# Four mixing layers (RWKV, stick-breaking, sparse attention) with feed-forward blocks

A Trainium2 kernel in Tile, and a series of changes to it. Each change is traced through the code, then its result is given.

`trunk` runs four layers over 256 tokens of width 1024. Layers 0 and 3 mix with `rwkv`, layer 1 with `stick` and layer 2 with `dsa`, and each is followed by `ffn`. Engine calls go to queues of a `Plan`, which records them as operations with their predecessors; `plan.emit` then issues them to the engines under `tc.manual_schedule()`. SBUF tiles share slots through named groups such as `s0`, `s8` or `t`, and PSUM banks come from groups such as `ps` and `g`. The weights in `wts` arrive in pieces of 1024 columns, which `piece` returns as high and low parts and `mm3` multiplies in three terms, and each mixer adds its output to the residual `xt` through `out_half`.

## The inputs

The reference program's inputs, by name, type and shape:

~~~text
x: float32 [1, 256, 1024]
norm_mix: float32 [4, 1024]
norm_ffn: float32 [4, 1024]
ffn_w_gu: float32 [4, 1024, 5632]
ffn_w_down: float32 [4, 2816, 1024]
rw_mix: float32 [2, 6, 1024]
rw_w_rkv: float32 [2, 3, 1024, 1024]
rw_w0: float32 [2, 1024]
rw_w1: float32 [2, 1024, 64]
rw_w2: float32 [2, 64, 1024]
rw_a0: float32 [2, 1024]
rw_a1: float32 [2, 1024, 64]
rw_a2: float32 [2, 64, 1024]
rw_g1: float32 [2, 1024, 160]
rw_g2: float32 [2, 160, 1024]
rw_v0: float32 [1, 1024]
rw_v1: float32 [1, 1024, 32]
rw_v2: float32 [1, 32, 1024]
rw_k_k: float32 [2, 1024]
rw_k_a: float32 [2, 1024]
rw_r_k: float32 [2, 16, 64]
rw_ln_w: float32 [2, 1024]
rw_ln_b: float32 [2, 1024]
rw_w_out: float32 [2, 1024, 1024]
sb_w_qkv: float32 [1, 1024, 3072]
sb_w_out: float32 [1, 1024, 1024]
ds_w_in: float32 [1, 1024, 3656]
ds_q_norm: float32 [1, 64]
ds_k_norm: float32 [1, 64]
ds_w_out: float32 [1, 1024, 1024]
~~~

## The kernel

This version passes the check below. Parts that the changes do not touch are left out, as marked.

~~~python
import collections
import heapq
import math
from contextlib import ExitStack
import numpy as np
import concourse.bass as bass
import concourse.tile as tile
from concourse import mybir
from concourse._compat import with_exitstack
F32 = mybir.dt.float32
F32R = mybir.dt.float32r
BF16 = mybir.dt.bfloat16
AF = mybir.ActivationFunctionType
ALU = mybir.AluOpType
AX = mybir.AxisListType
PSUM = bass.MemoryType.PSUM
DRAM = bass.MemoryType.DRAM
P = 128
S = 256
D = 1024
NC = D // P
NF = 11
C = 64
NCH = S // C
HD = 64
NIDX = 8
NSEL = 64
GRAN = 2048
PIECE = 1024
RAWS = 4
TS = 12
XMS = 4
NEG = -1.0e30
DECAY = -math.exp(-0.5)
VECS = (
# ... lines 36 to 40 left out
VIDX = {n: i for i, n in enumerate(VECS)}
CONSTS = [("ident", 128), ("bones", 128), ("center", 128), ("mstrict", 64), ("mincl", 64),
          ("ntri", 128), ("nones", 128), ("msb", 128),
          ("rot", 128), ("dupi", 128), ("dupr", 128), ("cos", 256), ("sin", 256)]
COFF = {}
# ... lines 46 to 49 left out
NCONST = _o
CSPLIT = [0, COFF["ntri"][0], COFF["rot"][0], NCONST]
# ... lines 52 to 69 left out
    def covers(self, o):
        return self.mask is None and self.p0 <= o.p0 and self.p1 >= o.p1 and self.lo <= o.lo and self.hi >= o.hi
class Buf:
    def __init__(self, pool, shape, dtype, group, name, kind):
        self.pool, self.shape, self.dtype, self.group, self.name, self.kind = pool, list(shape), dtype, group, name, kind
        self.width = int(np.prod(shape[1:]))
        self.writes, self.reads, self.ops, self.roots = [], [], [], []
        self.real = self.slot = None
    def view(self):
        return View(self, (), 0, self.shape[0], np.arange(self.width).reshape(self.shape[1:]), self.dtype)
    def get(self):
        if self.real is None:
            kw = {} if self.slot is None else {"tag": self.slot, "bufs": 1}
            self.real = self.pool.tile(self.shape, self.dtype, name=self.name, **kw)
        return self.real
class View:
    def __init__(self, buf, steps, p0, p1, cols, dtype):
        self.buf, self.steps, self.p0, self.p1, self.cols, self.dtype = buf, steps, p0, p1, cols, dtype
    def _with(self, step, p0=None, p1=None, cols=None, dtype=None):
        return View(self.buf, self.steps + (step,), self.p0 if p0 is None else p0, self.p1 if p1 is None else p1,
                    self.cols if cols is None else cols, dtype or self.dtype)
# ... lines 91 to 98 left out
    def rearrange(self, pattern, **sizes):
        step = ("rearrange", pattern, sizes)
        if self.buf.kind == "dram":
            return self._with(step)
        def parse(text):
            side, group = [], None
            for tok in text.replace("(", " ( ").replace(")", " ) ").split():
                if tok == "(":
                    group = []
                elif tok == ")":
                    side, group = side + [group], None
                elif group is not None:
                    group.append(tok)
                else:
                    side.append([tok])
            return side
        left, right = map(parse, pattern.split("->"))
        dims = []
        for g, n in zip(left[1:], self.cols.shape):
            known = int(np.prod([sizes.get(t, 1) for t in g]))
            dims += [(t, sizes.get(t, n // known if len(g) > 1 else n)) for t in g]
        names = [t for t, _ in dims]
        c = self.cols.reshape([n for _, n in dims])
        c = c.transpose([names.index(t) for g in right[1:] for t in g])
        size = dict(dims)
        return self._with(step, cols=c.reshape([int(np.prod([size[t] for t in g])) for g in right[1:]]))
    def to_broadcast(self, shape):
        return self._with(("to_broadcast", list(shape)), cols=np.broadcast_to(self.cols, shape[1:]))
    def bitcast(self, dtype):
        return self._with(("bitcast", dtype), dtype=dtype)
# ... lines 129 to 138 left out
    def region(self):
        if self.buf.kind != "sbuf":
            return Region(0, 1, [0], 1)
        return Region(self.p0, self.p1, self.cols, self.buf.width)
    @property
    def size(self):
        return int(self.cols.size) if self.buf.kind != "dram" else 0
class Op:
    def __init__(self, eng):
        self.eng, self.instrs, self.cost, self.table, self.cols = eng, [], 0.0, None, 0.0
        self.preds, self.succs, self.alts, self.warmer, self.parts = set(), [], {}, False, False
        self.bufs, self.method = [], None
class Queue:
    def __init__(self, plan, name):
        self.plan, self.name = plan, name
    def __getattr__(self, method):
        return lambda *args, **kw: self.plan.record(self.name, method, args, kw)
TABLES = {AF.Ln: "natural_log_exp_and_others", AF.Exp: "natural_log_exp_and_others", AF.Sigmoid: "sigmoid_and_others",
          AF.Tanh: "sigmoid_and_others", AF.Silu: "silu_and_others"}
ALTS = {("any", "copy"): [("scalar", "copy"), ("vector", "tensor_copy")],
        ("any", "tensor_tensor"): [("vector", "tensor_tensor"), ("gpsimd", "tensor_tensor")],
        ("any", "memset"): [("gpsimd", "memset"), ("vector", "memset")]}
WINDOW, BUSY = 3413.0, 3300.0
WARMERS = 2
ROW = 3
GAP = 1100.0
RESERVES = (1, 2, 3, 4, 5, 6)
FREE = ("raw", "xm")
BIAS = {"vector": 2.0}
ALPHA, MARGIN = 4.0, 2000.0
SWITCH = 0.0
FULL, PART, TINY, TRANS = 218.0, 81.0, 30.0, 109.0
LATENCY = {"tensor": 200, "scalar": 130, "vector": 130, "gpsimd": 110, "sync": 2000}
# ... lines 172 to 200 left out
def _columns(method, out, ins):
    w, x = ins[:2]
    if method == "transpose":
        return x.size
    if w.dtype != F32:
        return x.size
    return 4 * x.size * (w.p1 - w.p0) / P * min(1.0, w.size / P) if w.size > 32 else 0.0
class Plan:
    def __init__(self):
        self.ops, self.bufs, self.unit_op, self.groups = [], [], None, {}
    def queue(self, name):
        return Queue(self, name)
    def tile(self, pool, shape, dtype, group, name, kind="sbuf"):
        b = Buf(pool, shape, dtype, group, name, kind)
        self.bufs.append(b)
        return b.view()
    def unit(self):
        plan = self
        class Unit:
            def __enter__(self):
                plan.unit_op = Op("tensor")
            def __exit__(self, *_):
                op, plan.unit_op = plan.unit_op, None
                plan._add(op)
        return Unit()
    def _add(self, op):
        op.preds.discard(op)
        op.idx = len(self.ops)
        self.ops.append(op)
# ... lines 230 to 256 left out
    def _access(self, op, v, write):
# ... lines 258 to 277 left out
        b.ops.append(op)
    def after(self, op, preds):
        op.preds |= set(preds)
    def _prepare(self, counts):
# ... lines 282 to 331 left out
        def push(o):
            for e in o.alts or (o.eng,):
                heapq.heappush(pending[e], (o.at, o.idx, o))
# ... lines 335 to 350 left out
        def take(want):
            for b, k in want:
                del slots[b.group][k]
                b.slot = f"{b.group}_{k}"
# ... lines 355 to 361 left out
        def wake(g, at):
            again, blocked[g] = blocked[g], []
            for w in again:
                if w.start is None:
                    w.at = max(w.at, at)
                    push(w)
        def filled(t):
            while recent and recent[0][0] <= t - WINDOW:
                recent.popleft()
            return sum(c * min(1.0, (e - t + WINDOW) / d) for e, d, c in recent)
# ... lines 372 to 388 left out
        def sooner(o, e, t):
            c = o.alts[e][1] if o.alts else o.cost
            for at, _, q in pending[e]:
                if at < t + c and q.start is None and q.rank > o.rank + MARGIN and t + c - at > ALPHA * (at - t):
                    return True
            return False
# ... lines 395 to 503 left out
    def _lat(o, s):
        if o.eng == s.eng:
            return 0.0 if not o.instrs or o.eng in ("tensor", "sync") else 100.0
        if o.eng == "sync":
            return 2000.0
        return LATENCY[o.eng]
    def emit(self, nc, counts, warmer):
        def real(a):
            return a.real() if isinstance(a, View) else a
# ... lines 513 to 521 left out
def trunk(ctx: ExitStack, tc: tile.TileContext, xT_in, vecs_in, wts, lora_in, consts_in, id32_in, outT, order, layers=None):
    nc = tc.nc
    ctx.enter_context(tc.manual_schedule())
    sb = ctx.enter_context(tc.tile_pool(name="sb", bufs=1))
    psum = ctx.enter_context(tc.tile_pool(name="psum", bufs=1, space=PSUM))
    dram = ctx.enter_context(tc.tile_pool(name="dram", bufs=1, space=DRAM))
# ... lines 528 to 531 left out
    def T(shape, group=None, name="t", dtype=F32):
        return plan.tile(sb, [P] + list(shape), dtype, group, name)
    def t1(name):
        return T([S], "t", name)
    def bank(name, group="ps"):
        return plan.tile(psum, [P, 512], F32, group, name, "psum")
# ... lines 538 to 545 left out
    def load_consts(k, group=None):
        ct[k] = T([CSPLIT[k + 1] - CSPLIT[k]], group, f"consts{k}")
        sp.dma_start(ct[k], consts_in[:, CSPLIT[k]:CSPLIT[k + 1]])
    def consts0():
        load_consts(0)
        pool.tensor_copy(identb, cst("ident"))
        anye.copy(bonesr, cst("bones"))
    def cst(name):
        o, w = COFF[name]
        k = max(i for i in range(3) if CSPLIT[i] <= o)
        return ct[k][:, o - CSPLIT[k]:o - CSPLIT[k] + w]
    def vec(name, c):
        return vt[:, VIDX[name], c:c + 1]
# ... lines 559 to 570 left out
    def f(ap):
        return ap.bitcast(F32)
    def piece(key):
# ... lines 574 to 580 left out
        return h, l
    def mm3(out, w, x, start, stop):
        (wh, wl), (xh, xl) = w, x
        pe.matmul(out, wh, xh, start=start, stop=False)
        pe.matmul(out, wh, xl, start=False, stop=False)
        pe.matmul(out, wl, xh, start=False, stop=stop)
    def split(h, l, src):
        anye.copy(h, src)
        dve.tensor_tensor(l, src, f(h), op=ALU.subtract)
    def exact(out, w, x, hl):
        split(hl[0], hl[1], x)
        with unit():
            pe.matmul(out, w, hl[0], start=True, stop=False)
            pe.matmul(out, w, hl[1], start=False, stop=True)
    def v3(t, n):
        return t.rearrange("p (k m) -> p k m", k=n)
    def ab(t):
        return t.rearrange("p (a b) -> p a b", a=2)
    def flat(t):
        return t.rearrange("p a b -> p (a b)")
    def gemm2(key, xs, name):
        out = bank(name, "g")
        for c in range(NC):
            if c % 4 == 0:
                wh, wl = [v3(t, 4) for t in piece(key + (c // 4,))]
            with unit():
                for i in range(2):
                    sl = slice(i * P, (i + 1) * P)
                    mm3(out[:, i * S:(i + 1) * S], (wh[:, c % 4, sl], wl[:, c % 4, sl]), xs(c),
                        start=(c == 0 and i == 0), stop=(c == NC - 1 and i == 1))
        return out
    def out_half(key, half, xs, after):
        for j in range(4):
            o = bank("po", "g")
            wh, wl = [v3(t, 4) for t in piece(key + (half, j))]
            for k in range(4):
                with unit():
                    for n in range(2):
                        sl = slice(n * P, (n + 1) * P)
                        mm3(o[:, n * S:(n + 1) * S], (wh[:, k, sl], wl[:, k, sl]), xs(k),
                            start=(k == 0 and n == 0), stop=(k == 3 and n == 1))
            dve.tensor_tensor(xt[j], xt[j], ab(o), op=ALU.add)
            if half == 1:
                after(j)
# ... lines 625 to 660 left out
    def rstd_bcast(summed=False):
        if summed:
            ss = nstate["ss"]
        else:
            ss = bank("ss")
            for i in range(2):
                pe.matmul(ss[:, :S], ones, nstate["acc"][:, i, :], start=(i == 0), stop=(i == 1))
        return rsqrt_of(ss[:, :S], S, "rstd", 1.0 / D, eps_rms)
# ... lines 669 to 675 left out
    def xg_of():
        h, l = nstate["xgh"], nstate["xgl"]
        return lambda c: (h[:, c, :], l[:, c, :])
    def ffn(layer, after):
        xs = xg_of()
        dn = [bank(f"dn{b}") for b in range(4)]
        rsb = None
        def gu(i):
            nonlocal rsb
            g = gemm2(("g", layer, i), xs, "gate")
            if i == 0:
                rsb = rstd_bcast()[:, None, :].to_broadcast([P, 2, S])
# ... lines 688 to 690 left out
            act.activation(gs, gs, AF.Silu)
            u = gemm2(("u", layer, i), xs, "up")
            dve.tensor_tensor(us, ab(u), rsb, op=ALU.mult)
            dve.tensor_tensor(us, us, gs, op=ALU.mult)
            h = T([2, 2, S], ("s8", "BV")[i % 2], "hhl", F32R)
            split(h[:, 0], h[:, 1], us)
            return h[:, 0], h[:, 1]
        def down(i, h):
            last = i == NF - 1
            w = [piece(("d", layer, i, k)) for k in range(2)]
            for b, k in ([(b, k) for b in range(4) for k in range(2)] if last else
                         [(b, k) for k in range(2) for b in range(4)]):
                with unit():
                    for n in range(2):
                        sl = slice((2 * b + n) * P, (2 * b + n + 1) * P)
                        mm3(dn[b][:, n * S:(n + 1) * S], (w[k][0][:, sl], w[k][1][:, sl]),
                            (h[0][:, k, :], h[1][:, k, :]),
                            start=(i == 0 and n == 0 and k == 0), stop=(last and n == 1 and k == 1))
                if last and k == 1:
                    dve.tensor_tensor(xt[b], xt[b], ab(dn[b]), op=ALU.add)
                    after(b)
        prev = gu(0)
        for i in range(1, NF):
            cur = gu(i)
            down(i - 1, prev)
            prev = cur
        down(NF - 1, prev)
    halves = ((0, slice(0, 64), slice(64, 128)), (1, slice(64, 128), slice(0, 64)))
    def c4(ap):
        return ap.rearrange("p (c t) -> p c t", c=NCH)
    def qc(ap):
        return ap.rearrange("p a b -> p (a b)")
    def rwkv(j, layer, after):
        lw = T([3584], "QC", "lora")
        sp.dma_start(lw[:, :1024], lora_in[j][:, :1024])
        sp.dma_start(lw[:, 1024:], lora_in[j][:, 1024:3584])
        w1a1, l2 = v3(lw[:, :1024], 8), lw[:, 1024:2048]
        g1a, g1b = v3(lw[:, 2048:3072], 8), v3(lw[:, 3072:], 8)
        rs = rstd_bcast(True)
        h, dh = T([NC, S + 1], "s0", "h"), T([NC, S], "s1", "dh")
        anye.memset(h[:, :, 0:1], 0.0)
        def xm(name, c):
            t = T([S], "xm", "xm")
            dve.scalar_tensor_tensor(t, dh[:, c, :], vec(f"{name}{j}", c), h[:, c, 1:], op0=ALU.mult, op1=ALU.add)
            return t
        def xm_tiles(k):
            return T([NC, S], f"{k}h", "xmh", F32R), T([NC, S], f"{k}l", "xml", F32R)
        def make_xm(name, hl, c):
            t = xm(name, c)
            anye.copy(hl[0][:, c, :], t)
            anye.tensor_tensor(hl[1][:, c, :], t, f(hl[0][:, c, :]), op=ALU.subtract)
        def of(hl):
            return lambda c: (hl[0][:, c, :], hl[1][:, c, :])
        for c in range(NC):
            dve.scalar_tensor_tensor(h[:, c, 1:], xt[c // 2][:, c % 2, :], vec(f"nm{layer}", c), rs,
                                     op0=ALU.mult, op1=ALU.mult)
            anye.tensor_tensor(dh[:, c, :], h[:, c, :S], h[:, c, 1:], op=ALU.subtract)
        xk, k_ = xm_tiles("xk"), T([4, 2, S], "BV", "k")
        kacc = [bank("kp") for b in range(2)]
        la = bank("lora_in")
        for c in range(NC):
            if c % 2 == 0:
                wh, wl = [v3(t, 2) for t in piece(("ka", j, c // 2))]
            make_xm("mk", xk, c)
            xw = xm("mw", c), xm("ma", c)
# ... lines 756 to 759 left out
            for b in range(2):
                with unit():
                    for n in range(2):
                        sl = slice((2 * b + n) * P, (2 * b + n + 1) * P)
                        mm3(kacc[b][:, n * S:(n + 1) * S], (wh[:, c % 2, sl], wl[:, c % 2, sl]), of(xk)(c),
                            start=(c == 0 and n == 0), stop=(c == NC - 1 and n == 1))
        for b in range(2):
            anye.copy(flat(k_[:, b]), kacc[b])
        for b in range(2, 4):
            anye.copy(flat(k_[:, b]), gemm2(("rk", j, b), of(xk), "kp"))
        def kps(p):
            return k_[:, p // 2, p % 2, :]
        tl = T([2, S], "sqa", "tl")
        anye.memset(tl, 0.0)
        act.activation(tl[:64, 0], la[:64, :S], AF.Tanh)
        anye.copy(tl[64:, 1], la[64:, :S])
        Et, Ft = T([NC, S], "s7", "Et"), T([NC, S], "s8", "Ft")
        for p in range(NC):
            pw = bank("lw")
            pe.matmul(pw, l2[:, p * P:(p + 1) * P], flat(tl), start=True, stop=True)
            act.activation(Et[:, p, :], pw[:, :S], AF.Sigmoid, bias=vec(f"w0{j}", p))
            act.activation(Ft[:, p, :], pw[:, S:], AF.Sigmoid, bias=vec(f"a0{j}", p))
        sg = T([2, S], "sq", "sg")
        sga, sgb = sg[:, 0, :], sg[:, 1, :]
        pga, pgb = bank("g1a"), bank("g1b")
        for c in range(NC):
            xg, xl = xm("mg", c), xm("mv", c) if j == 1 else None
            with unit():
                pe.matmul(pga[:, :S], g1a[:, c, :], xg, start=(c == 0), stop=(c == NC - 1))
                pe.matmul(pgb[:32, :S], g1b[:, c, :32], xg, start=(c == 0), stop=(c == NC - 1))
                if j == 1:
                    pe.matmul(pgb[32:64, :S], g1b[:, c, 32:], xl, start=(c == 0), stop=(c == NC - 1))
        act.activation(sga, pga[:, :S], AF.Sigmoid)
        act.activation(sgb[:32], pgb[:32, :S], AF.Sigmoid)
        if j == 1:
            anye.copy(sgb[32:64], pgb[32:64, :S])
        xr = xm_tiles("xg")
        for c in range(NC):
            make_xm("mr", xr, c)
        Dt, dc = T([NC, NCH, C + 1], "s6", "Dt"), T([NC, NCH], "dc", "dc")
        anye.memset(Dt[:, :, :, 0:1], 1.0)
        PR = T([NC, NCH, 2, C], "PR", "PR")
        for p in range(NC):
            L = t1("L")
            dve.tensor_tensor_scan(L, flat(chmask), Et[:, p, :], 0.0, op0=ALU.mult, op1=ALU.add)
            act.activation(Dt[:, p, :, 1:], c4(L), AF.Exp, scale=DECAY)
            di = t1("di")
            act.activation(di, L, AF.Exp, scale=-DECAY)
# ... lines 808 to 819 left out
        QC = T([NC, NCH, 2, C], "QC", "QC")
        kks = T([NC], "kks", "kks")
        dve.tensor_scalar(kks, vt[:, VIDX[f"kk{j}"], :], 2.0 ** 10, None, op0=ALU.mult)
        for p in range(NC):
# ... lines 824 to 834 left out
            for hh, r, rb in halves:
                anye.tensor_tensor(QC[r, p, :, hh, :], c4(kk)[r], c4(Ft[:, p, :])[r], op=ALU.mult)
                anye.tensor_tensor(QC[r, p, :, 1 - hh, :], c4(kps(p))[r], c4(Et[:, p, :])[r], op=ALU.mult)
        pool.tensor_copy(dc, Dt[:, :, :, C])
        AT = T([NC, S], "s0", "AT")
        for p in range(NC):
            o = bank("at")
            with unit():
                for c in range(NCH):
                    for hh, r, rb in halves:
                        pe.matmul(o[r, c * C:(c + 1) * C], QC[r, p, c, hh, :], PR[r, p, c, 0, :], start=True, stop=True)
            anye.copy(AT[:, p], o[:, :S])
        scr = plan.tile(dram, [4, 32, 32, 32], F32, None, f"scr{j}", "dram")
        for g in range(4):
            b = g % 2
            sp.dma_start(scr[g].rearrange("u i t -> i u t"),
                         AT.rearrange("p a (c t) -> p (a c) t", c=NCH)[g * 32:(g + 1) * 32, :, b * 32:(b + 1) * 32])
        xi2 = T([2, 32, 32], "s7", "xi2")
        ab_, XI = xi2[:, 0], xi2[:, 1]
        sp.dma_start(ab_, scr.rearrange("g u i t -> (g u) i t"))
        sp.dma_start(XI, id32_in)
        xtmp = T([S], "xtmp", "xtmp")
        for i in range(31):
# ... lines 858 to 860 left out
            dve.tensor_tensor(t, a, b, op=ALU.mult)
            dve.tensor_tensor(XI[:, :i + 1, i + 1:], XI[:, :i + 1, i + 1:], t, op=ALU.subtract)
        scx = plan.tile(dram, [4, 32, 32, 32], F32, None, f"scx{j}", "dram")
        XT = T([NC * NCH, C], "s8", "XT")
        anye.memset(XT, 0.0)
        sp.dma_start(scx.rearrange("g u i t -> (g u) i t"), XI)
        for g in range(4):
            b = g % 2
            sp.dma_start(XT[g * 32:(g + 1) * 32, :, b * 32:(b + 1) * 32], scx[g].rearrange("u i t -> i u t"))
        Bt = T([NC, S], "s1", "Bt")
        SR = [T([NC, NCH, C], t, "SR") for t in ("xgh", "xgl")]
# ... lines 872 to 874 left out
        for p in range(NC):
            for hh, r, rb in halves:
                o = bank("sc")
                with unit():
                    for c in range(NCH):
                        pe.matmul(o[:, c * P:(c + 1) * P], qc(QC[r, p, c, :, :]), qc(PR[r, p, c, :, :]),
                                  start=True, stop=True)
                o4 = o.rearrange("p (c a t) -> p c a t", c=NCH, a=2)
                dve.tensor_tensor(c4(Bt[:, p])[rb], o4[rb, :, 0, :], mst_b[rb], op=ALU.mult)
                dve.tensor_tensor(SR[hh][:, p], o4[:, :, 1, :], minc_b, op=ALU.mult)
        pr = T([NC, S], "s6", "pr")
        for p in range(NC):
            for hh, r, rb in halves:
                anye.tensor_tensor(c4(pr[:, p, :])[r], PR[r, p, :, 1, :], QC[r, p, :, 1 - hh, :], op=ALU.mult)
        lg = [T([PIECE], f"lg{i}", f"lg{i}") for i in range(2)]
        for i in range(2):
            sp.dma_start(lg[i], lora_in[j][:, 3584 + i * PIECE:3584 + (i + 1) * PIECE])
        for n in range(4):
            vp = gemm2(("rv", j, n), of(xv), "vp")
            vps = ab(vp)
            Vn = vfirst[n]
            if j == 0:
                anye.copy(Vn, vps)
                continue
            for i in range(2):
                p = 2 * n + i
                pv_ = bank("pv")
                pe.matmul(pv_[:, :S], lg[1][32:64, p * P:(p + 1) * P], sgb[32:64], start=True, stop=True)
                sv = t1("sv")
                act.activation(sv, pv_[:, :S], AF.Sigmoid, bias=vec("v0", p))
                d_ = t1("vd")
                dve.tensor_tensor(d_, Vn[:, i], vps[:, i], op=ALU.subtract)
                anye.tensor_tensor(d_, d_, sv, op=ALU.mult)
                dve.tensor_tensor(Vn[:, i], d_, vps[:, i], op=ALU.add)
        for p in range(NC):
            o = bank("qct")
            with unit():
                for c in range(NCH):
                    pe.transpose(o[:, c * P:(c + 1) * P], qc(QC[:, p, c, :, :]), ident)
            anye.copy(QC[:, p].rearrange("p a b c -> p (a b c)"), o)
        UV = [T([NC, NCH, C], f"xk{k}", "UV") for k in "hl"]
        BV = T([NC, S], "BV", "BV")
        for p in range(NC):
# ... lines 918 to 924 left out
            for hh, r, rb in halves:
                anye.copy(UV[hh][rb, p], c4(o[rb, :S]))
            o = bank("bv")
            with unit():
                for c in range(NCH):
                    for hh, r, rb in halves:
                        pe.matmul(o[r, c * C:(c + 1) * C], Bt[rb, p, c * C:(c + 1) * C], UV[hh][rb, p, c, :],
                                  start=True, stop=True)
            anye.copy(BV[:, p], o[:, :S])
        for p in range(NC):
            prs = t1("prs")
            act.activation(prs, pr[:, p], AF.Copy, scale=vec(f"rk{j}", p))
            bn = bank("bn")
            exact(bn[:, :S], bonesr, prs, [T([S], "t", "prhl", F32R) for _ in range(2)])
            dve.tensor_tensor(pr[:, p], bn[:, :S], vfirst[p // 2][:, p % 2], op=ALU.mult)
        gT = T([NC, S], "s7", "gT")
        for p in range(NC):
            pg = bank("pg")
            with unit():
                pe.matmul(pg[:, :S], lg[0][:, p * P:(p + 1) * P], sga, start=True, stop=False)
                pe.matmul(pg[:, :S], lg[1][:32, p * P:(p + 1) * P], sgb[:32], start=False, stop=True)
            anye.copy(gT[:, p, :], pg[:, :S])
        def combine(p):
            us = slice(p * NCH, (p + 1) * NCH)
            xd = t1("xd")
            dve.transpose(xd, flat(XT[:, us, :]))
            z, zs, z2 = bank("cmb1"), t1("zs"), bank("cmb2")
            with unit():
                for c in range(NCH):
                    for lo in (0, 64):
                        hi = lo + 32
                        pe.matmul(z[hi:hi + 32, c * 32:(c + 1) * 32], AT[lo:hi, p, c * C + 32:(c + 1) * C],
                                  xd[lo:hi, c * C:c * C + 32], start=True, stop=True)
            for hi in (32, 96):
                anye.copy(zs[hi:hi + 32, :P], z[hi:hi + 32, :P])
            with unit():
                for c in range(NCH):
                    for lo in (0, 64):
                        hi = lo + 32
                        pe.matmul(z2[lo:hi, c * 32:(c + 1) * 32], zs[hi:hi + 32, c * 32:(c + 1) * 32],
                                  XT[hi:hi + 32, p * NCH + c, 32:], start=True, stop=True)
            for lo in (0, 64):
                dve.tensor_scalar(XT[lo:lo + 32, us, 32:], z2[lo:lo + 32, :P].rearrange("p (c t) -> p c t", c=NCH),
                                  -1.0, None, op0=ALU.mult)
        class Chain:
            def __init__(self, p0):
                self.p0, self.Sp = p0, None
                self.Y = bank("Y")
# ... lines 973 to 1020 left out
        def post(p, Y, yhl):
# ... lines 1022 to 1028 left out
            dve.tensor_tensor(sd, Y, sd, op=ALU.mult)
            dve.tensor_scalar(sd, sd, vec(f"lw{j}", p), vec(f"lb{j}", p), op0=ALU.mult, op1=ALU.add)
            anye.tensor_tensor(sd, sd, pr[:, p], op=ALU.add)
            anye.tensor_tensor(sd, sd, gT[:, p], op=ALU.mult)
            split(yhl[:, 0, p % 4, :], yhl[:, 1, p % 4, :], sd)
        for p in range(NC):
            combine(p)
        for half in range(2):
# ... lines 1037 to 1041 left out
            for q in range(4):
                post(4 * half + q, ch[q // 2].Y[:, (q % 2) * S:(q % 2 + 1) * S], yhl)
            out_half(("ro", j), half, lambda k: (yhl[:, 0, k, :], yhl[:, 1, k, :]), after)
    W3 = S + P
    def v_gemm(vt_, key, xs, rsc, k):
        o = bank("vps", "g")
        for c in range(NC):
            if c % 4 == 0:
                wh, wl = [v3(t, 4) for t in piece(key + (c // 4,))]
            xh, xl = xs(c)
            with unit():
                for tb in range(2):
                    tsl = slice(tb * P, (tb + 1) * P)
                    out = o[:, tb * S:(tb + 1) * S]
                    pe.matmul(out, xh[:, tsl], wh[:, c % 4, :], start=(c == 0 and tb == 0), stop=False)
                    pe.matmul(out, xh[:, tsl], wl[:, c % 4, :], start=False, stop=False)
                    pe.matmul(out, xl[:, tsl], wh[:, c % 4, :], start=False, stop=(c == NC - 1 and tb == 1))
        for tb in range(2):
            act.activation(vt_[:, k, tb, :], o[:, tb * S:(tb + 1) * S], AF.Copy, scale=rsc[:, tb:tb + 1])
    def pv(o, hh, v, vcol, at):
        r = slice(hh * 64, hh * 64 + 64)
        pe.matmul(o[r, :S], v[:, 0, vcol:vcol + 64], at[:, :S], start=True, stop=False)
        pe.matmul(o[r, P:S], v[:, 1, vcol:vcol + 64], at[:, S:], start=False, stop=True)
    def stick(layer, after):
        xs = xg_of()
        load_consts(1, "BV")
        msb, ntri = T([P], "lg0", "msb", BF16), T([P], "lg1", "ntri", F32R)
        pool.tensor_copy(msb, cst("msb"))
        anye.copy(ntri, cst("ntri"))
        ohl = [T([2, 4, S], f"s{h}", "ohl", F32R) for h in range(2)]
        qk_, vt_, es_ = T([8, 2, S], "QC", "qk"), T([4, 2, S], "s8", "va"), T([5, 2, W3], "PR", "e")
        ats_ = [T([2, 2, W3], f"xk{k}", "at") for k in "hl"]
        ehl_ = [T([2, 2, W3], f"s{6 + i}", "ehl", F32R) for i in range(2)]
        rs = rsc = rq = None
        for p in range(8):
            o = gemm2(("sqk", p), xs, "qk")
            if p == 0:
                rs, rsc = rstd_bcast(), rstd_col()
                rq = t1("rq")
                dve.tensor_scalar(rq, rs, HD ** -0.5, None, op0=ALU.mult)
            q, k = qk_[:, p, 0], qk_[:, p, 1]
            dve.tensor_tensor(q, o[:, :S], rq, op=ALU.mult)
            dve.tensor_tensor(k, o[:, S:], rs, op=ALU.mult)
            if p % 2 == 0:
                v_gemm(vt_, ("sv", p // 2), xs, rsc, p // 2)
            zs = []
            for hh in range(2):
                r = slice(hh * 64, hh * 64 + 64)
                z = bank("z")
                with unit():
                    pe.matmul(z[:, :S], k[r, :P], q[r, :], start=True, stop=False)
                    pe.matmul(z[:, S:W3], k[r, P:], q[r, P:], start=False, stop=False)
                    pe.matmul(z[:, :P], identb, msb, start=False, stop=False)
                    pe.matmul(z[:, S:W3], identb, msb, start=False, stop=True)
                zs.append(z)
            at = ats_[p % 2][:, (p // 2) % 2]
            for hh in range(2):
# ... lines 1099 to 1102 left out
                dve.scalar_tensor_tensor(e, z[:, :W3], 0.0, e, op0=ALU.max, op1=ALU.add)
                split(eh, el, e)
                with unit():
                    pe.matmul(z[:, :W3], ntri, eh, start=False, stop=False, skip_group_check=True)
                    pe.matmul(z[:, :W3], ntri, el, start=False, stop=False, skip_group_check=True)
                    pe.matmul(z[:, P:S], cst("nones"), e[:, S:], start=False, stop=True, skip_group_check=True)
                act.activation(at[:, hh], z[:, :W3], AF.Exp)
            o = bank("attn_o")
            with unit():
                for hh in range(2):
                    pv(o, hh, vt_[:, p // 2], (p % 2) * P + hh * 64, at[:, hh])
            oh = ohl[p // 4]
            split(oh[:, 0, p % 4, :], oh[:, 1, p % 4, :], o[:, :S])
            if p == 5:
                out_half(("so", 0), 0, lambda k: (ohl[0][:, 0, k, :], ohl[0][:, 1, k, :]), after)
        out_half(("so", 0), 1, lambda k: (ohl[1][:, 0, k, :], ohl[1][:, 1, k, :]), after)
    def dsa(layer, after):
        xs = xg_of()
        load_consts(2, "BV")
        cosb = cst("cos")[:, None, :].to_broadcast([P, 2, S])
        sinb = cst("sin")[:, None, :].to_broadcast([P, 2, S])
        cols = (slice(0, P), slice(P, W3))
        ohl = [T([2, 4, S], f"s{h}", "ohl", F32R) for h in range(2)]
        qa_, qk_, vt_ = T([8, 2, S], "QC", "qa"), T([8, 2, S], "PR", "qk"), T([4, 2, S], "s8", "va")
        qi_, sqs = T([2, 2, S], "lg1", "qi"), T([4, 2, S], "xkh", "sqs")
        prs_, w_ = T([5, W3], "s6", "prs"), T([5, W3], "xkl", "w")
        hl_ = T([2, 2, 2, S], "s7", "rhl", F32R)
        rotr = T([P], "lg0", "rotr", F32R)
        anye.copy(rotr, cst("rot"))
        ips = [gemm2(("di", 0), xs, "qi")]
        rs, rsc = rstd_bcast(), rstd_col()
        rsb = rs[:, None, :].to_broadcast([P, 2, S])
        ips.append(gemm2(("di", 1), xs, "qi"))
        wh, wl = [v3(t, 8) for t in piece(("dk",))]
        o = bank("kiwi")
        for c in range(0, NC, 2):
            with unit():
                for i in range(c, c + 2):
                    mm3(o[:, :S], (wh[:, i, :], wl[:, i, :]), xs(i), start=(i == 0), stop=(i == NC - 1))
        kw = t1("kw")
        dve.tensor_tensor(kw, o[:, :S], rs, op=ALU.mult)
        def flat2(t):
            return [flat(t[:, i]) for i in range(2)]
        def rope(b, a, name, hl):
            ro = bank(name)
            exact(ro, rotr, flat(a), flat2(hl))
            anye.tensor_tensor(b, a, cosb, op=ALU.mult)
            dve.tensor_tensor(a, ab(ro), sinb, op=ALU.mult)
            dve.tensor_tensor(b, b, a, op=ALU.add)
# ... lines 1152 to 1186 left out
        anye.memset(sc[:64, 64:128], -3.0e38)
        anye.memset(sc[:64, P + 192:], -3.0e38)
        m8 = t1("m8")
        for r in range(NSEL // 8):
            for tb in range(2):
                s_, m = sc[:, cols[tb]], m8[:, tb * 8:(tb + 1) * 8]
                dve.max(m, s_)
                dve.match_replace(s_, m, s_, -3.3e38)
        mk = T([W3], "sq", "mk", BF16)
        dve.tensor_scalar(mk, sc, -3.2e38, NEG, op0=ALU.is_gt, op1=ALU.mult)
        for p in range(8):
            o = gemm2(("dqk", p), xs, "qk")
            if p % 2 == 0:
                v_gemm(vt_, ("dv", p // 2), xs, rsc, p // 2)
            a, b = qa_[:, p], qk_[:, p]
            dve.tensor_tensor(a, ab(o), rsb, op=ALU.mult)
            sq = sqs[:, 2 + p % 2]
            act.activation(flat(sq), flat(a), AF.Square)
            ss = bank("qss")
            exact(ss, bonesr, flat(sq), flat2(hl_[:, p % 2]))
            act.activation(flat(sq), ss, AF.Ln, bias=eps_rms, scale=1.0 / HD)
            act.activation(flat(sq), flat(sq), AF.Exp, scale=-0.5)
            for i, n in enumerate(("qn", "kn")):
                dve.scalar_tensor_tensor(a[:, i, :], a[:, i, :], vec(n, 0), sq[:, i, :], op0=ALU.mult, op1=ALU.mult)
            rope(b, a, "qrot", hl_[:, p % 2])
            v = vt_[:, p // 2]
            pts = []
            for hh in range(2):
# ... lines 1215 to 1232 left out
                with unit():
                    for k in range(3):
                        pe.transpose(t[:, k * P:(k + 1) * P], pr[:, k * P:(k + 1) * P], cst("ident"))
                pt = w_[:, 1 + (2 * p + hh) % 4]
                anye.copy(pt, t[:, :W3])
                pts.append(pt)
            o = bank("attn_o")
            with unit():
                for hh in range(2):
                    pv(o, hh, v, (p % 2) * P + hh * 64, pts[hh])
            oh = ohl[p // 4]
            split(oh[:, 0, p % 4, :], oh[:, 1, p % 4, :], o[:, :S])
            if p == 5:
                out_half(("do", 0), 0, lambda k: (ohl[0][:, 0, k, :], ohl[0][:, 1, k, :]), after)
        out_half(("do", 0), 1, lambda k: (ohl[1][:, 0, k, :], ohl[1][:, 1, k, :]), after)
    subs = _subs(layers)
    def prep_for(s):
        if s is None:
            return lambda j: sp.dma_start(outT[:, 2 * j:2 * j + 2, :], xt[j])
        kind, i = s
        return lambda j: prep_chunk(j, f"nf{i}" if kind == "ffn" else f"nm{i}", kind != "rwkv")
    for j in range(4):
        prep_for(subs[0])(j)
    consts0()
    for k, (kind, i) in enumerate(subs):
        after = prep_for(subs[k + 1] if k + 1 < len(subs) else None)
        if kind == "rwkv":
            rwkv(i // 3, i, after)
        else:
            {"stick": stick, "dsa": dsa, "ffn": ffn}[kind](i, after)
    wx = sb.tile([P, S], BF16, name="warm_x")
    nc.vector.memset(wx, 1.0)
    wo = psum.tile([P, 512], F32, name="warm_o")
    plan.emit(nc, {"ps": 5, "g": 2, "xm": XMS, "raw": RAWS, "wh": 3, "wl": 3, "t": TS},
              lambda: [nc.tensor.matmul(wo[:, :S], wx[:, :P], wx, start=True, stop=True) for _ in range(WARMERS)])
def _rows(w, r0, nr, c0, n):
    return w[r0:r0 + nr * P, c0:c0 + n].reshape(nr, P, n).transpose(1, 0, 2).reshape(P, nr * n)
def _pad(a, w, rows=P):
    out = np.zeros((rows, w), np.float32)
    out[:a.shape[0], :a.shape[1]] = a
    return out
def _piece(d, key):
    k = key[0]
    if k in "gu":
        _, i, n, h = key
        return _rows(d["ffn_w_gu"][i], 512 * h, 4, (NF * 256 if k == "u" else 0) + 256 * n, 256)
    if k == "d":
        _, i, n, h = key
        return _rows(d["ffn_w_down"][i], 256 * n + P * h, 1, 0, D)
    if k == "ka":
        return _rows(d["rw_w_rkv"][key[1], 1], 256 * key[2], 2, 0, 512)
    if k in ("rr", "rk", "rv"):
        _, j, n, h = key
        return _rows(d["rw_w_rkv"][j, ("rr", "rk", "rv").index(k)], 512 * h, 4, 256 * n, 256)
    if k in ("ro", "so", "do"):
        w = d["rw_w_out"][key[1]] if k == "ro" else d["sb_w_out" if k == "so" else "ds_w_out"][0]
        return _rows(w, 512 * key[2], 4, 256 * key[3], 256)
    w = d["sb_w_qkv" if k[0] == "s" else "ds_w_in"][0]
    if k[1:] == "qk":
        _, p, h = key
        return np.concatenate([w[512 * h:512 * h + 512, o + p * P:o + (p + 1) * P].reshape(4, P, P) for o in (0, D)],
                              2).transpose(1, 0, 2).reshape(P, PIECE)
    if k[1:] == "v":
        _, n, h = key
        return _rows(w, 512 * h, 4, 2 * D + 256 * n, 256)
    if k == "di":
        _, n, h = key
        return _rows(w, 512 * h, 4, 3 * D + 256 * n, 256)
    assert k == "dk"
    return _rows(_pad(w[:, 3 * D + 512:], P, D), 0, 8, 0, P)
def _subs(layers=None):
    subs = []
    for i in range(4):
        subs.append(("rwkv" if i % 3 == 0 else "stick" if i == 1 else "dsa", i))
        subs.append(("ffn", i))
    return subs if layers is None else [subs[i] for i in layers]
def _npieces(layers=None):
    return sum({"rwkv": 32, "stick": 32, "dsa": 37, "ffn": 66}[k] for k, _ in _subs(layers))
def _lora(d, j):
    w1, w2, a1, a2 = (d[k][j] for k in ("rw_w1", "rw_w2", "rw_a1", "rw_a2"))
    g1, g2, v1, v2 = d["rw_g1"][j], d["rw_g2"][j], d["rw_v1"][0], d["rw_v2"][0]
    return np.concatenate([_rows(np.concatenate([w1, a1], 1), 0, 8, 0, 128), np.concatenate([w2, a2], 0),
                           _rows(g1, 0, 8, 0, 128), _rows(np.concatenate([g1[:, 128:], v1], 1), 0, 8, 0, 64),
                           g2[:128], _pad(np.concatenate([g2[128:], v2], 0), 1024)], 1)
NLORA = 1024 * 3 + 512 + 2048
def _vectors(d):
    def ch(v):
        return np.asarray(v).reshape(NC, P).T
    v = {}
    for i in range(4):
        v[f"nm{i}"] = ch(d["norm_mix"][i])
        v[f"nf{i}"] = ch(d["norm_ffn"][i])
    for j in range(2):
        for n, k in enumerate(("mr", "mk", "mv", "mw", "ma", "mg")):
            v[f"{k}{j}"] = ch(d["rw_mix"][j, n])
        for k, n in (("w0", "rw_w0"), ("a0", "rw_a0"), ("kk", "rw_k_k"), ("ka", "rw_k_a"), ("rk", "rw_r_k"),
                     ("lw", "rw_ln_w"), ("lb", "rw_ln_b")):
            v[f"{k}{j}"] = ch(d[n][j])
    v["v0"] = ch(d["rw_v0"][0])
    for k, n in (("qn", "ds_q_norm"), ("kn", "ds_k_norm")):
        v[k] = np.repeat(np.tile(d[n][0], 2)[:, None], NC, 1)
    return np.ascontiguousarray(np.stack([v[n] for n in VECS], 1))
def _constants():
# ... lines 1336 to 1359 left out
    c["msb"] = np.where(i[:, None] >= i[None, :], NEG, 0.0)
    return np.ascontiguousarray(np.concatenate([np.asarray(c[n], np.float32) for n, _ in CONSTS], 1))
_ARGS = ("xT", "vecs", "wts", "lora", "consts", "id32")
def _build(nc, layers=None):
    shapes = {"xT": (P, NC, S), "vecs": (P, len(VECS), NC), "wts": (_npieces(layers), P, PIECE), "lora": (2, P, NLORA),
              "consts": (P, NCONST), "id32": (P, 32, 32)}
    args = [nc.dram_tensor(f"in_{n}_dram", shapes[n], F32, kind="ExternalInput").ap() for n in _ARGS]
    args.append(nc.dram_tensor("out_0_dram", (P, NC, S), F32, kind="ExternalOutput").ap())
# ... lines 1368 to 1393 left out
~~~

## The check

Each version is built for the chip and then run in the instruction-level simulator with its race detector on. The run must end, and the outputs must be finite and agree with the reference within bounds. A version can fail by a data race (a PSUM bank conflict among them), a semaphore race, a deadlock, NaN or inf, wrong values, a read of memory that it has not written, or a refusal by the build. The simulator fills memory that was never written with NaN and refuses most reads of bytes that still belong to an earlier tile. Tile gives a tile its slot at its first write; tiles of one tag take their slots in the order in which the code first writes them, while other ready work may be reordered; a deadlock over slots is found when the kernel is built.

## Change 1, to the kernel above

~~~diff
--- before.py
+++ after.py
@@ -1082,8 +1082,8 @@
             q, k = qk_[:, p, 0], qk_[:, p, 1]
             dve.tensor_tensor(q, o[:, :S], rq, op=ALU.mult)
             dve.tensor_tensor(k, o[:, S:], rs, op=ALU.mult)
-            if p % 2 == 0:
-                v_gemm(vt_, ("sv", p // 2), xs, rsc, p // 2)
+            for n in {0:[],1:[0],2:[1],4:[2],6:[3]}.get(p, ()):
+                v_gemm(vt_, ("sv", n), xs, rsc, n)
             zs = []
             for hh in range(2):
                 r = slice(hh * 64, hh * 64 + 64)
@@ -1113,8 +1113,7 @@
                     pv(o, hh, vt_[:, p // 2], (p % 2) * P + hh * 64, at[:, hh])
             oh = ohl[p // 4]
             split(oh[:, 0, p % 4, :], oh[:, 1, p % 4, :], o[:, :S])
-            if p == 5:
-                out_half(("so", 0), 0, lambda k: (ohl[0][:, 0, k, :], ohl[0][:, 1, k, :]), after)
+        out_half(("so", 0), 0, lambda k: (ohl[0][:, 0, k, :], ohl[0][:, 1, k, :]), after)
         out_half(("so", 0), 1, lambda k: (ohl[1][:, 0, k, :], ohl[1][:, 1, k, :]), after)
     def dsa(layer, after):
         xs = xg_of()
@@ -1196,8 +1195,8 @@
         dve.tensor_scalar(mk, sc, -3.2e38, NEG, op0=ALU.is_gt, op1=ALU.mult)
         for p in range(8):
             o = gemm2(("dqk", p), xs, "qk")
-            if p % 2 == 0:
-                v_gemm(vt_, ("dv", p // 2), xs, rsc, p // 2)
+            for n in {0:[],1:[0],2:[1],4:[2],6:[3]}.get(p, ()):
+                v_gemm(vt_, ("dv", n), xs, rsc, n)
             a, b = qa_[:, p], qk_[:, p]
             dve.tensor_tensor(a, ab(o), rsb, op=ALU.mult)
             sq = sqs[:, 2 + p % 2]
@@ -1242,8 +1241,7 @@
                     pv(o, hh, v, (p % 2) * P + hh * 64, pts[hh])
             oh = ohl[p // 4]
             split(oh[:, 0, p % 4, :], oh[:, 1, p % 4, :], o[:, :S])
-            if p == 5:
-                out_half(("do", 0), 0, lambda k: (ohl[0][:, 0, k, :], ohl[0][:, 1, k, :]), after)
+        out_half(("do", 0), 0, lambda k: (ohl[0][:, 0, k, :], ohl[0][:, 1, k, :]), after)
         out_half(("do", 0), 1, lambda k: (ohl[1][:, 0, k, :], ohl[1][:, 1, k, :]), after)
     subs = _subs(layers)
     def prep_for(s):
~~~

In both `stick` and `dsa` the change computes the four V slices at iterations 1, 2, 4 and 6, and moves the first `out_half` call behind the loop over `p`. Two things are to be checked: whether both halves of `ohl` stay intact until the `out_half` calls read them, and whether every slice `vt_[:, p // 2]` is written by `v_gemm` before `pv` reads it.

`split(oh[:, 0, p % 4, :], oh[:, 1, p % 4, :], o[:, :S])` takes `oh = ohl[p // 4]`. Iterations 0 to 3 fill the four positions of `ohl[0]` in group `s0`, and iterations 4 to 7 those of `ohl[1]` in group `s1`. The later splits write the other tile, and `out_half` calls `after(j)` only under `if half == 1`. Both halves are intact when the `out_half` calls read them.

The writer of `vt_` is `act.activation(vt_[:, k, tb, :], ...)` in `v_gemm`. In `stick`, p = 0 gets the list `[]`, so no `v_gemm` is called, and `pv` then reads `vt_[:, p // 2]`, slice 0. Slice 0 is written in iteration 1, so the read has no earlier write to wait for.

`vt_` is in group `s8`, which `ffn` used for `hhl` at i = 10, with 1024 columns. Slice 0, columns 0 to 511, still carries that tile's bytes. `dsa` has the same empty entry, but `_subs` puts `stick` at layer 1 and `dsa` at layer 2, so `stick` is met first.

Verdict: it reads memory that it has not written, or goes out of bounds.

Result: the version read memory that it had not written, or went out of bounds.

~~~text
RuntimeError: Attempt to read data for sbuf tensor va_5566 (id: 634) accessed memory that's potentially conflicting with
  - hhl_5128 (line 83, id: 582)
~~~

## Change 2, to the kernel above

~~~diff
--- before.py
+++ after.py
@@ -1082,8 +1082,8 @@
             q, k = qk_[:, p, 0], qk_[:, p, 1]
             dve.tensor_tensor(q, o[:, :S], rq, op=ALU.mult)
             dve.tensor_tensor(k, o[:, S:], rs, op=ALU.mult)
-            if p % 2 == 0:
-                v_gemm(vt_, ("sv", p // 2), xs, rsc, p // 2)
+            for n in {0:[0],1:[1],3:[2],5:[3]}.get(p, ()):
+                v_gemm(vt_, ("sv", n), xs, rsc, n)
             zs = []
             for hh in range(2):
                 r = slice(hh * 64, hh * 64 + 64)
@@ -1113,8 +1113,7 @@
                     pv(o, hh, vt_[:, p // 2], (p % 2) * P + hh * 64, at[:, hh])
             oh = ohl[p // 4]
             split(oh[:, 0, p % 4, :], oh[:, 1, p % 4, :], o[:, :S])
-            if p == 5:
-                out_half(("so", 0), 0, lambda k: (ohl[0][:, 0, k, :], ohl[0][:, 1, k, :]), after)
+        out_half(("so", 0), 0, lambda k: (ohl[0][:, 0, k, :], ohl[0][:, 1, k, :]), after)
         out_half(("so", 0), 1, lambda k: (ohl[1][:, 0, k, :], ohl[1][:, 1, k, :]), after)
     def dsa(layer, after):
         xs = xg_of()
@@ -1196,8 +1195,8 @@
         dve.tensor_scalar(mk, sc, -3.2e38, NEG, op0=ALU.is_gt, op1=ALU.mult)
         for p in range(8):
             o = gemm2(("dqk", p), xs, "qk")
-            if p % 2 == 0:
-                v_gemm(vt_, ("dv", p // 2), xs, rsc, p // 2)
+            for n in {0:[],1:[0],2:[1],4:[2],6:[3]}.get(p, ()):
+                v_gemm(vt_, ("dv", n), xs, rsc, n)
             a, b = qa_[:, p], qk_[:, p]
             dve.tensor_tensor(a, ab(o), rsb, op=ALU.mult)
             sq = sqs[:, 2 + p % 2]
@@ -1242,8 +1241,7 @@
                     pv(o, hh, v, (p % 2) * P + hh * 64, pts[hh])
             oh = ohl[p // 4]
             split(oh[:, 0, p % 4, :], oh[:, 1, p % 4, :], o[:, :S])
-            if p == 5:
-                out_half(("do", 0), 0, lambda k: (ohl[0][:, 0, k, :], ohl[0][:, 1, k, :]), after)
+        out_half(("do", 0), 0, lambda k: (ohl[0][:, 0, k, :], ohl[0][:, 1, k, :]), after)
         out_half(("do", 0), 1, lambda k: (ohl[1][:, 0, k, :], ohl[1][:, 1, k, :]), after)
     subs = _subs(layers)
     def prep_for(s):
~~~

The change issues `v_gemm` at iterations 0, 1, 3 and 5 in `stick` and at 1, 2, 4 and 6 in `dsa`, and moves both first `out_half` calls behind their loops. Two things are to be checked: whether in each function `v_gemm` writes `vt_[:, p // 2]` before `pv` reads it, and whether the pieces of `wts` still match the order of the `piece` calls.

In `stick`, `v_gemm` writes slices 0, 1, 2 and 3 of `vt_` in iterations 0, 1, 3 and 5. `pv` first reads `vt_[:, p // 2]` for these slices in iterations 0, 2, 4 and 6, and in iteration 0 the `v_gemm` call stands above `pv`. Every slice is written first there.

In `dsa` the dictionary begins `{0:[],1:[0]`, so iteration 0 calls no `v_gemm`. It still sets `v = vt_[:, p // 2]`, slice 0, and calls `pv(o, hh, v, ...)`. The write of slice 0 comes one iteration later, so nothing orders a write before this read. The new `vt_` is in group `s8`, where the preceding `ffn` placed `hhl` at i = 10; slice 0 lies within that tile's 1024 columns. The matmul reads bytes of the earlier tile.

Each `v_gemm` takes two pieces, so the totals stay 16 + 8 + 8 = 32 for `stick` and 4 + 1 + 16 + 8 + 8 = 37 for `dsa`, as in `_npieces`. `_piece` cuts columns by the `n` in the key. The fault is the read in `dsa`.

Verdict: it reads memory that it has not written, or goes out of bounds.

Result: the version read memory that it had not written, or went out of bounds.

~~~text
RuntimeError: Attempt to read data for sbuf tensor va_9405 (id: 1011) accessed memory that's potentially conflicting with
  - hhl_8657 (line 83, id: 932)
~~~

## Change 3, to the kernel above

~~~diff
--- before.py
+++ after.py
@@ -1082,8 +1082,8 @@
             q, k = qk_[:, p, 0], qk_[:, p, 1]
             dve.tensor_tensor(q, o[:, :S], rq, op=ALU.mult)
             dve.tensor_tensor(k, o[:, S:], rs, op=ALU.mult)
-            if p % 2 == 0:
-                v_gemm(vt_, ("sv", p // 2), xs, rsc, p // 2)
+            for n in {0:[0],1:[1],3:[2],5:[3]}.get(p, ()):
+                v_gemm(vt_, ("sv", n), xs, rsc, n)
             zs = []
             for hh in range(2):
                 r = slice(hh * 64, hh * 64 + 64)
@@ -1113,8 +1113,7 @@
                     pv(o, hh, vt_[:, p // 2], (p % 2) * P + hh * 64, at[:, hh])
             oh = ohl[p // 4]
             split(oh[:, 0, p % 4, :], oh[:, 1, p % 4, :], o[:, :S])
-            if p == 5:
-                out_half(("so", 0), 0, lambda k: (ohl[0][:, 0, k, :], ohl[0][:, 1, k, :]), after)
+        out_half(("so", 0), 0, lambda k: (ohl[0][:, 0, k, :], ohl[0][:, 1, k, :]), after)
         out_half(("so", 0), 1, lambda k: (ohl[1][:, 0, k, :], ohl[1][:, 1, k, :]), after)
     def dsa(layer, after):
         xs = xg_of()
@@ -1196,8 +1195,8 @@
         dve.tensor_scalar(mk, sc, -3.2e38, NEG, op0=ALU.is_gt, op1=ALU.mult)
         for p in range(8):
             o = gemm2(("dqk", p), xs, "qk")
-            if p % 2 == 0:
-                v_gemm(vt_, ("dv", p // 2), xs, rsc, p // 2)
+            for n in {0:[0],1:[1],3:[2],5:[3]}.get(p, ()):
+                v_gemm(vt_, ("dv", n), xs, rsc, n)
             a, b = qa_[:, p], qk_[:, p]
             dve.tensor_tensor(a, ab(o), rsb, op=ALU.mult)
             sq = sqs[:, 2 + p % 2]
@@ -1242,8 +1241,7 @@
                     pv(o, hh, v, (p % 2) * P + hh * 64, pts[hh])
             oh = ohl[p // 4]
             split(oh[:, 0, p % 4, :], oh[:, 1, p % 4, :], o[:, :S])
-            if p == 5:
-                out_half(("do", 0), 0, lambda k: (ohl[0][:, 0, k, :], ohl[0][:, 1, k, :]), after)
+        out_half(("do", 0), 0, lambda k: (ohl[0][:, 0, k, :], ohl[0][:, 1, k, :]), after)
         out_half(("do", 0), 1, lambda k: (ohl[1][:, 0, k, :], ohl[1][:, 1, k, :]), after)
     subs = _subs(layers)
     def prep_for(s):
~~~

In both `stick` and `dsa` the change issues `v_gemm` at iterations 0, 1, 3 and 5, and moves the first `out_half` call behind the loop over `p`. Two things are to be checked: whether each slice of `vt_` is written before the first `pv` that reads it, and whether `ohl[0]` keeps its values until the moved `out_half` reads them.

`v_gemm` writes `vt_[:, k, tb, :]` for both values of `tb`, so one call fills all 512 columns of a slice. In both functions it fills slices 0, 1, 2 and 3 in iterations 0, 1, 3 and 5. `pv` reads slice `p // 2`, first in iterations 0, 2, 4 and 6. In iteration 0 the call stands above `pv`; the other three slices are written one iteration before their first read. Writes in iterations 1, 3 and 5 go to slices 1, 2 and 3, while `pv` there reads slices 0, 1 and 2. The operand `rsc` is set under `if p == 0` above the call in `stick`, and before the loop in `dsa`. Every slice is written first.

`oh = ohl[p // 4]` sends iterations 0 to 3 to `ohl[0]`, group `s0`, and iterations 4 to 7 to `ohl[1]`, group `s1`. The moved `out_half` reads `ohl[0]` after the last iteration, when all four positions are filled and the later splits have written the other tile. It adds into `xt[j]` before the half-1 call does, and `after(j)` runs only under `if half == 1`. `ohl[0]` keeps its values.

Verdict: it passes the check.

Result: the version passed the check.

## Change 4, on top of change 3

~~~diff
--- before.py
+++ after.py
@@ -721,9 +721,9 @@
     def qc(ap):
         return ap.rearrange("p a b -> p (a b)")
     def rwkv(j, layer, after):
-        lw = T([3584], "QC", "lora")
+        lw = T([4 * PIECE], "QC", "lora")
         sp.dma_start(lw[:, :1024], lora_in[j][:, :1024])
-        sp.dma_start(lw[:, 1024:], lora_in[j][:, 1024:3584])
+        sp.dma_start(lw[:, 1024:], lora_in[j][:, 1024:4096])
         w1a1, l2 = v3(lw[:, :1024], 8), lw[:, 1024:2048]
         g1a, g1b = v3(lw[:, 2048:3072], 8), v3(lw[:, 3072:], 8)
         rs = rstd_bcast(True)
@@ -786,13 +786,13 @@
             xg, xl = xm("mg", c), xm("mv", c) if j == 1 else None
             with unit():
                 pe.matmul(pga[:, :S], g1a[:, c, :], xg, start=(c == 0), stop=(c == NC - 1))
-                pe.matmul(pgb[:32, :S], g1b[:, c, :32], xg, start=(c == 0), stop=(c == NC - 1))
+                pe.matmul(pgb[:96, :S], g1b[:, c, :96], xg, start=(c == 0), stop=(c == NC - 1))
                 if j == 1:
-                    pe.matmul(pgb[32:64, :S], g1b[:, c, 32:], xl, start=(c == 0), stop=(c == NC - 1))
+                    pe.matmul(pgb[96:, :S], g1b[:, c, 96:], xl, start=(c == 0), stop=(c == NC - 1))
         act.activation(sga, pga[:, :S], AF.Sigmoid)
-        act.activation(sgb[:32], pgb[:32, :S], AF.Sigmoid)
+        act.activation(sgb[:96], pgb[:96, :S], AF.Sigmoid)
         if j == 1:
-            anye.copy(sgb[32:64], pgb[32:64, :S])
+            anye.copy(sgb[96:], pgb[96:, :S])
         xr = xm_tiles("xg")
         for c in range(NC):
             make_xm("mr", xr, c)
@@ -886,9 +886,8 @@
         for p in range(NC):
             for hh, r, rb in halves:
                 anye.tensor_tensor(c4(pr[:, p, :])[r], PR[r, p, :, 1, :], QC[r, p, :, 1 - hh, :], op=ALU.mult)
-        lg = [T([PIECE], f"lg{i}", f"lg{i}") for i in range(2)]
-        for i in range(2):
-            sp.dma_start(lg[i], lora_in[j][:, 3584 + i * PIECE:3584 + (i + 1) * PIECE])
+        g2b = T([PIECE], "lg1", "g2b")
+        sp.dma_start(g2b, lora_in[j][:, 5 * PIECE:])
         for n in range(4):
             vp = gemm2(("rv", j, n), of(xv), "vp")
             vps = ab(vp)
@@ -899,7 +898,7 @@
             for i in range(2):
                 p = 2 * n + i
                 pv_ = bank("pv")
-                pe.matmul(pv_[:, :S], lg[1][32:64, p * P:(p + 1) * P], sgb[32:64], start=True, stop=True)
+                pe.matmul(pv_[:, :S], g2b[96:, p * P:(p + 1) * P], sgb[96:], start=True, stop=True)
                 sv = t1("sv")
                 act.activation(sv, pv_[:, :S], AF.Sigmoid, bias=vec("v0", p))
                 d_ = t1("vd")
@@ -937,12 +936,23 @@
             bn = bank("bn")
             exact(bn[:, :S], bonesr, prs, [T([S], "t", "prhl", F32R) for _ in range(2)])
             dve.tensor_tensor(pr[:, p], bn[:, :S], vfirst[p // 2][:, p % 2], op=ALU.mult)
+        g2 = T([PIECE], "raw", "g2a")
+        sp.dma_start(g2, lora_in[j][:, 4 * PIECE:5 * PIECE])
+        g2a = T([PIECE], "wh", "g2h", F32R), T([PIECE], "wl", "g2l", F32R)
+        split(*g2a, g2)
+        g2r, sbr = T([PIECE], "wh", "g2r", F32R), T([S], "t", "sbr", F32R)
+        sah = T([S], "t", "sah", F32R), T([S], "t", "sal", F32R)
+        anye.copy(g2r[:96], g2b[:96])
+        dve.tensor_tensor(g2r[32:64], g2b[32:64], f(g2r[32:64]), op=ALU.subtract)
+        split(*sah, sga)
+        anye.copy(sbr[:96], sgb[:96])
+        dve.tensor_tensor(sbr[64:96], sgb[64:96], f(sbr[64:96]), op=ALU.subtract)
         gT = T([NC, S], "s7", "gT")
         for p in range(NC):
             pg = bank("pg")
             with unit():
-                pe.matmul(pg[:, :S], lg[0][:, p * P:(p + 1) * P], sga, start=True, stop=False)
-                pe.matmul(pg[:, :S], lg[1][:32, p * P:(p + 1) * P], sgb[:32], start=False, stop=True)
+                mm3(pg[:, :S], [t[:, p * P:(p + 1) * P] for t in g2a], sah, start=True, stop=False)
+                pe.matmul(pg[:, :S], g2r[:96, p * P:(p + 1) * P], sbr[:96], start=False, stop=True)
             anye.copy(gT[:, p, :], pg[:, :S])
         def combine(p):
             us = slice(p * NCH, (p + 1) * NCH)
@@ -1082,7 +1092,7 @@
             q, k = qk_[:, p, 0], qk_[:, p, 1]
             dve.tensor_tensor(q, o[:, :S], rq, op=ALU.mult)
             dve.tensor_tensor(k, o[:, S:], rs, op=ALU.mult)
-            for n in {0:[0],1:[1],3:[2],5:[3]}.get(p, ()):
+            for n in {0:[],1:[0],2:[1],4:[2],6:[3]}.get(p, ()):
                 v_gemm(vt_, ("sv", n), xs, rsc, n)
             zs = []
             for hh in range(2):
@@ -1195,7 +1205,7 @@
         dve.tensor_scalar(mk, sc, -3.2e38, NEG, op0=ALU.is_gt, op1=ALU.mult)
         for p in range(8):
             o = gemm2(("dqk", p), xs, "qk")
-            for n in {0:[0],1:[1],3:[2],5:[3]}.get(p, ()):
+            for n in {0: [0], 1: [1], 3: [2], 5: [3]}.get(p, ()):
                 v_gemm(vt_, ("dv", n), xs, rsc, n)
             a, b = qa_[:, p], qk_[:, p]
             dve.tensor_tensor(a, ab(o), rsb, op=ALU.mult)
@@ -1310,9 +1320,9 @@
     w1, w2, a1, a2 = (d[k][j] for k in ("rw_w1", "rw_w2", "rw_a1", "rw_a2"))
     g1, g2, v1, v2 = d["rw_g1"][j], d["rw_g2"][j], d["rw_v1"][0], d["rw_v2"][0]
     return np.concatenate([_rows(np.concatenate([w1, a1], 1), 0, 8, 0, 128), np.concatenate([w2, a2], 0),
-                           _rows(g1, 0, 8, 0, 128), _rows(np.concatenate([g1[:, 128:], v1], 1), 0, 8, 0, 64),
-                           g2[:128], _pad(np.concatenate([g2[128:], v2], 0), 1024)], 1)
-NLORA = 1024 * 3 + 512 + 2048
+                           _rows(g1, 0, 8, 0, 128), _rows(np.concatenate([g1[:, 128:]] * 3 + [v1], 1), 0, 8, 0, 128),
+                           g2[:128], np.concatenate([g2[128:]] * 3 + [v2], 0)], 1)
+NLORA = 6 * PIECE
 def _vectors(d):
     def ch(v):
         return np.asarray(v).reshape(NC, P).T
~~~

The change widens the packed `lora` array, computes the gate product from `F32R` high and low parts, and issues `v_gemm` in `stick` at iterations 1, 2, 4 and 6. Two things are to be checked: whether the row groups of `g2r` and `sbr` pair into the intended product terms, and whether `stick` writes each slice of `vt_` before `pv` reads it.

`_lora` packs three copies of `g1[:, 128:]` before `v1`, so `sgb[:96]` holds the 32 tail gate rows three times, and `g2b[:96]` the matching weight rows three times. After the copies and subtractions, `g2r` holds high, low, high from rows 0, 32 and 64, and `sbr` high, high, low. A matmul computes `lhsT.T @ rhs`, as the Trainium skill's page "TensorE: Matmul & The Clock Gate" states, so equal rows pair: high by high, low by high, high by low. These are the three terms of `mm3`, and the pairing holds.

In `stick` the dictionary now gives `[]` for p = 0 and `[0]` for p = 1. Iteration 0 therefore calls no `v_gemm`, yet its `pv` reads `vt_[:, p // 2]`, slice 0. The `act.activation` that fills slice 0 belongs to iteration 1, so the read has no earlier write to follow.

`vt_` is in group `s8`, which `ffn` of layer 0 used for `hhl` at i = 10. Slice 0 lies within that tile's 1024 columns, so the matmul reads bytes that still belong to `hhl`.

Verdict: it reads memory that it has not written, or goes out of bounds.

Result: the version read memory that it had not written, or went out of bounds.

~~~text
RuntimeError: Attempt to read data for sbuf tensor va_5598 (id: 640) accessed memory that's potentially conflicting with
  - hhl_5160 (line 83, id: 588)
~~~

## Change 5, on top of change 3

~~~diff
--- before.py
+++ after.py
@@ -1195,7 +1195,7 @@
         dve.tensor_scalar(mk, sc, -3.2e38, NEG, op0=ALU.is_gt, op1=ALU.mult)
         for p in range(8):
             o = gemm2(("dqk", p), xs, "qk")
-            for n in {0:[0],1:[1],3:[2],5:[3]}.get(p, ()):
+            for n in {0: [0], 1: [1], 3: [2], 5: [3]}.get(p, ()):
                 v_gemm(vt_, ("dv", n), xs, rsc, n)
             a, b = qa_[:, p], qk_[:, p]
             dve.tensor_tensor(a, ab(o), rsb, op=ALU.mult)
@@ -1310,9 +1310,9 @@
     w1, w2, a1, a2 = (d[k][j] for k in ("rw_w1", "rw_w2", "rw_a1", "rw_a2"))
     g1, g2, v1, v2 = d["rw_g1"][j], d["rw_g2"][j], d["rw_v1"][0], d["rw_v2"][0]
     return np.concatenate([_rows(np.concatenate([w1, a1], 1), 0, 8, 0, 128), np.concatenate([w2, a2], 0),
-                           _rows(g1, 0, 8, 0, 128), _rows(np.concatenate([g1[:, 128:], v1], 1), 0, 8, 0, 64),
-                           g2[:128], _pad(np.concatenate([g2[128:], v2], 0), 1024)], 1)
-NLORA = 1024 * 3 + 512 + 2048
+                           _rows(g1, 0, 8, 0, 128), _rows(np.concatenate([g1[:, 128:]] * 3 + [v1], 1), 0, 8, 0, 128),
+                           g2[:128], np.concatenate([g2[128:]] * 3 + [v2], 0)], 1)
+NLORA = 6 * PIECE
 def _vectors(d):
     def ch(v):
         return np.asarray(v).reshape(NC, P).T
~~~

The change repeats the columns of `g1` and the rows of `g2` from 128 on three times in `_lora`, sets `NLORA` to `6 * PIECE`, and reformats one dictionary in `dsa`. Two things are to be checked: whether the column ranges that `rwkv` loads into `lw` and `lg` match the packed layout, and whether the rows of `lg[1]` that its matmuls read hold the weights meant for them.

The third block of `_lora` ends at column 3072, and the fourth now spans 8 chunks of 128 columns, 3072 to 4096. `g2[:128]` follows at 4096 to 5120 and the stacked rows at 5120 to 6144. `rwkv` still loads `lora_in[j][:, 1024:3584]` and cuts `lw[:, 3072:]` into 8 chunks of 64. Chunk c = 1 is thus columns 64 to 127 of packed chunk 0, whose weights multiply `xg` of chunk 1. The column ranges no longer match.

`lg[0]` is loaded from 3584 to 4608: half of the widened fourth block, then columns 0 to 511 of `g2[:128]`. For p = 0 to 3 the gate matmul therefore multiplies `sga` by `g1` and `v1` columns. `lg[1]` comes from 4608 to 5632, and its rows 32 to 63, read as `v2`, hold rows of `g2`; `v2` now sits in rows 96 to 127.

All these ranges end below `NLORA` = 6144, so every load is in bounds and every operand is written. The dictionary in `dsa` keeps its entries. The gate `gT` is computed from the wrong weights, and the output takes wrong values.

Verdict: it gives wrong values.

Result: the version gave wrong values.

~~~text
output 0 (1, 256, 1024): relative error 1.384e+00 (under 2e-2 is asked for); farthest at (0, 95, 211): 52.08755874633789 for -21.648122787475586
~~~
